# A change to a kernel

A Trainium2 kernel in raw Bass. Each change is traced through the code before it is run; then its result is given, and at the end why.

## The inputs

From the reference program:

~~~python
D_MODEL = 1024
BATCH = 1
SEQ = 128
DEPTH = 2
DEC_BATCH = 1
DEC_SEQ = 256
PAST_LEN = 128
GRID_W = 64
N_MIXERS = 2
N_LAYERS_A = (DEPTH + 1) // 2
N_LAYERS_B = DEPTH // 2
HD_A = 64
H_A = D_MODEL // (2 * HD_A)
H_B = 16
HD_B = D_MODEL // H_B
NA_KH = 8
NA_KW = 16
ROPE_BASE = 10000.0
N_GROUPS = 4
EXP_PER_GROUP = 8
N_EXPERTS = N_GROUPS * EXP_PER_GROUP
TOP_K = 2
D_EXPERT = 512
MOE_BLOCK = 128
Q_BLOCK = 128
LN_EPS = 1e-5
DEEPNORM_ALPHA = (2.0 * DEPTH) ** 0.25
DEEPNORM_BETA = (8.0 * DEPTH) ** -0.25
kernel_name = 'hybrid_diffattn_natten_hmoe_prefix_step'
_drawn_inputs = setup_inputs
def setup_inputs(seed: int = 0) -> dict:
    key = jax.random.key(seed)
    ks = jax.random.split(key, 26)
    f32 = jnp.float32
    D = D_MODEL
    def nrm(k, shape, scale):
        return jax.random.normal(k, shape, f32) * scale
    return {
        'x_prompt': nrm(ks[0], (BATCH, SEQ, D), 1.0),
        'x_sample': nrm(ks[1], (DEC_BATCH, DEC_SEQ, D), 1.0),
        'cache_a_k': nrm(ks[2], (DEC_BATCH, N_LAYERS_A, PAST_LEN, 2 * H_A, HD_A), 1.0),
        'cache_a_v': nrm(ks[3], (DEC_BATCH, N_LAYERS_A, PAST_LEN, H_A, 2 * HD_A), 1.0),
        'cache_b_k': nrm(ks[4], (DEC_BATCH, N_LAYERS_B, PAST_LEN, H_B, HD_B), 1.0),
        'cache_b_v': nrm(ks[5], (DEC_BATCH, N_LAYERS_B, PAST_LEN, H_B, HD_B), 1.0),
        'c': nrm(ks[6], (DEC_BATCH, D), 1.0),
        'c_ctx': nrm(ks[7], (D,), 1.0),
        'w_ada': nrm(ks[8], (DEPTH, D, 6 * D), 0.5 * D ** -0.5),
        'b_ada': nrm(ks[9], (DEPTH, 6 * D), 0.02),
        'ln_g': 1.0 + nrm(ks[10], (DEPTH, 2, D), 0.02),
        'ln_b': nrm(ks[11], (DEPTH, 2, D), 0.02),
        'w_qkv_a': nrm(ks[12], (N_LAYERS_A, D, 3 * D), D ** -0.5),
        'lam_a': nrm(ks[13], (N_LAYERS_A, 4, HD_A), 0.1),
        'subln_a': 1.0 + nrm(ks[14], (N_LAYERS_A, 2 * HD_A), 0.02),
        'w_o_a': nrm(ks[15], (N_LAYERS_A, D, D), DEEPNORM_BETA * D ** -0.5),
        'w_qkv_b': nrm(ks[16], (N_LAYERS_B, D, 3 * D), D ** -0.5),
        'rpb_b': nrm(ks[17], (N_LAYERS_B, H_B, 2 * NA_KH - 1, 2 * NA_KW - 1), 0.02),
        'w_o_b': nrm(ks[18], (N_LAYERS_B, D, D), DEEPNORM_BETA * D ** -0.5),
        'w_rg': nrm(ks[19], (DEPTH, D, N_GROUPS), D ** -0.5),
        'b_rg': nrm(ks[20], (DEPTH, N_GROUPS), 0.01),
        'w_re': nrm(ks[21], (DEPTH, D, N_EXPERTS), D ** -0.5),
        'b_re': nrm(ks[22], (DEPTH, N_EXPERTS), 0.01),
        'w_gate': nrm(ks[23], (DEPTH, N_EXPERTS, D, D_EXPERT), D ** -0.5),
        'w_up': nrm(ks[24], (DEPTH, N_EXPERTS, D, D_EXPERT), D ** -0.5),
        'w_down': nrm(ks[25], (DEPTH, N_EXPERTS, D_EXPERT, D), DEEPNORM_BETA * D_EXPERT ** -0.5),
    }
def setup_inputs(seed=0):
    import zlib
    import numpy as np
    out = dict(_drawn_inputs(seed))
    spreads = {}
    factors = {'cache_b_k': 6.238,
     'cache_b_v': 5.197,
     'lam_a': 8.0,
     'subln_a': 31.501,
     'rpb_b': 200.0,
     'b_rg': 54.463,
     'b_re': 64.0}
    for name, (base, spread) in spreads.items():
        noise = np.random.default_rng([zlib.crc32(name.encode()), seed]).standard_normal(out[name].shape)
        drawn = base * np.exp(spread * noise) if base else spread * noise
        out[name] = jnp.asarray(drawn.astype(out[name].dtype))
    for name, factor in factors.items():
        out[name] = (out[name] * factor).astype(out[name].dtype)
    return out
~~~

## The kernel

This version passes the check below. Parts that the changes do not touch are left out, as marked.

~~~python
from contextlib import ExitStack
import math
import numpy as np
import concourse.bass as bass
from concourse import mybir
P = 128
D = 1024
KD = D // P
NT = 3
LAYERS = 2
HEADS = 16
HD = 64
PAIRS = HEADS // 2
# ... lines 14 to 23 left out
NB = (NT * P * TOPK + NE * (BLK - 1)) // BLK
NBX = NB + 2
RING = 6
HALVES = 2
GU, DN = 4, 2
POOL_CHUNKS = (3, 5)
CH = 2048
GRID_W = 64
# ... lines 32 to 37 stand in the diff
LAM_INIT = 0.8 - 0.6 * math.exp(0.0)
WO_N = 4
BIG = 1e30
F32 = mybir.dt.float32
F32R = mybir.dt.float32r
I32 = mybir.dt.int32
ACT = mybir.ActivationFunctionType
# ... lines 45 to 52 stand in the diff
T_NACT = T_CUM + N_CUM
T_NBLK, T_NLD, T_PRE, T_N = (T_NACT + i for i in (1, 2, 3, 5))
def constants():
    c = np.zeros((P, C_N), np.float32)
# ... lines 57 to 63 stand in the diff
    c[:, C_TOK:C_TOK + NT] = p[:, None] + P * np.arange(NT)[None, :]
    t = np.arange(256)
    pos = np.stack([t // GRID_W, t % GRID_W], -1).astype(np.float32)
    quarter = HD // 4
    inv = (np.float32(10000.0) ** (-np.arange(quarter, dtype=np.float32) / np.float32(quarter))).astype(np.float32)
    ang = (pos[:, :, None] * inv).reshape(2, P, 32)
    for i in range(2):
        c[:, C_ROPE + i * 64:C_ROPE + i * 64 + 32] = np.cos(ang[i])
        c[:, C_ROPE + i * 64 + 32:C_ROPE + i * 64 + 64] = np.sin(ang[i])
    q, k = p[:, None] % 64, np.arange(GRID_W)[None, :]
    start = np.clip(q - NA_KW // 2, 0, GRID_W - NA_KW)
    c[:, C_WIN:C_WIN + GRID_W] = np.where((k >= start) & (k < start + NA_KW), 0.0, -BIG)
    c[:, C_THR:C_THR + NTHR] = BLK * np.arange(NTHR)[None, :]
    c[:, C_SPARE] = TOPK * NT * P + 1 + p % BLK
    c[:, C_PIECE] = p // BLK
    for j in range(G):
        c[j, C_SEL + j * BLK:C_SEL + j * BLK + 2] = 1.0
    return c
def backbone_kernel(nc, x_prompt, x_sample, cache_a_k, cache_a_v, cache_b_k, cache_b_v, c, c_ctx,
                    w_ada, b_ada, ln_g, ln_b, w_qkv_a, lam_a, subln_a, w_o_a, w_qkv_b, rpb_b, w_o_b,
                    w_rg, b_rg, w_re, b_re, w_gate, w_up, w_down, consts,
                    y_prompt, y_sample, new_a_k, new_a_v, new_b_k, new_b_v):
    ctx = ExitStack()
    with ctx:
# ... lines 88 to 92 left out
        def sem(name):
            return ctx.enter_context(nc.semaphore(name))
        def sem2(name):
            return [sem(f"{name}_{l}") for l in range(LAYERS)]
        cst = sb("cst", [P, C_ZERO])
# ... lines 98 to 101 left out
        condr = sb("condr", [P, 2, KD])
# ... lines 103 to 116 left out
        rsum = sb("rsum", [P, 2 * HEADS])
# ... lines 118 to 129 left out
        (ring,) = overlay([("ring", [P, 2 * RING, CH], F32)])
        raw = ring[:, 0:RING, :]
        sb("raw_region", [P, RING * CH])
# ... lines 133 to 135 left out
        sb("large_region", [P, 2 * RING * CH])
        rope, t1 = overlay([("rope", [P, 4, 512], F32), ("t1", [P, D], F32)])
        (btab,) = overlay([("btab", [P, HEADS * BM * GRID_W], F32)])
        yo, xs, xg, sg, hp, hm, _, mst, mbias = overlay([
            ("yo", [P, WD], F32), ("xs", [P, KD, BLK], F32), ("xg", [P, WD], F32),
            ("sg", [P, FW], F32), ("hp", [P, FW], F32), ("hm", [P, G, BLK], F32),
            ("small_gap", [P, 3136 - (WD + KD * BLK + WD + 3 * FW)], F32), ("mst", [P, 2, 512], F32),
            ("mbias", [G, 2, 512], F32)])
        sb("small_region", [P, 6144])
        hTf = hT[:, :, :].rearrange("p k n -> p (k n)")
        prob = [hTf[:, 768 * i:768 * (i + 1)].rearrange("p (h n) -> p h n", h=2) for i in range(2)]
        probT = [hTf[:, 768 * (2 + i):768 * (3 + i)].rearrange("p (h n) -> p h n", h=2) for i in range(2)]
        oT = qT
# ... lines 149 to 155 stand in the diff
            return ps_t[:, 1024 * t:1024 * (t + 1)]
        ident = cst[:, C_ID:C_ID + P]
        ones = cst[:, C_ONE:C_ONE + P]
        tri = cst[:, C_TRI:C_TRI + P]
# ... lines 160 to 166 stand in the diff
        st_free = sem("st_free")
        cond_rdy = sem("cond_rdy")
        mt_ps, mt_rdy, hp_act, hp_dve = sem("mt_ps"), sem("mt_rdy"), sem("hp_act"), sem("hp_dve")
        mbias_ld = sem("mbias_ld")
        mblk_saved = [sem(f"mblk_saved{i}") for i in range(2)]
        mblk_ev = sem("mblk_ev")
# ... lines 173 to 179 stand in the diff
        qkv_done, qkv_ev = sem2("qkv_done"), sem2("qkv_ev")
        wo_done = sem2("wo_done")
        roped = sem("roped")
        qk_ps, qT_ev, kT_ev = sem2("qk_ps"), sem2("qT_ev"), sem2("kT_ev")
        sc_done, negm_rdy, exp_done, comb_done = sem2("sc_done"), sem2("negm_rdy"), sem2("exp_done"), sem2("comb_done")
        pT_done, pT_ev, pv_done, o_ev, o_rdy = sem2("pT_done"), sem2("pT_ev"), sem2("pv_done"), sem2("o_ev"), sem2("o_rdy")
        oT_ps, oT_rdy = sem2("oT_ps"), sem2("oT_rdy")
        xm_rdy, xmod_w, xT_ps, xT_rdy = sem2("xm_rdy"), sem2("xmod_w"), sem2("xT_ps"), sem2("xT_rdy")
# ... lines 188 to 190 left out
        moe_land = [[sem(f"moe_land{l}_{i}") for i in range(RING)] for l in range(LAYERS)]
# ... lines 192 to 195 left out
        pool_steps, sp_steps = sem("pool_steps"), sem("sp_steps")
        sq_done, sq_rdy, hn_rdy = sem("sq_done"), sem("sq_rdy"), sem("hn_rdy")
        yg_ld = [[sem(f"yg_ld{l}_{t}") for t in range(NT)] for l in range(LAYERS)]
        x_rdy, y_half, nmr_rdy = sem2("x_rdy"), sem2("y_half"), sem("nmr_rdy")
        h_last, y_out = sem("h_last"), sem("y_out")
# ... lines 201 to 226 left out
        def wait_chunk(eng, n):
            eng.wait_ge(st_land[n % RING], 16 * (n // RING + 1))
        def table(eng, col, lo, hi):
            return eng.value_load(tabi[0:1, bass.ds(col, 1)] if not isinstance(col, int) else tabi[0:1, col:col + 1],
# ... lines 231 to 240 left out
        def _(sp):
            def load_ada(i, k):
                n = ada_chunk(i, k)
                lo = (i % 3) * CH
                sp.wait_ge(st_free, n + 1)
                if k == 0:
                    sp.dma_start(mbias[:, i % 2, :], b_ada[i // 3, lo:lo + CH].rearrange("(j n) -> j n", j=G))\
                        .then_inc(mbias_ld, 16)
                sp.dma_start(raw[:, n % RING, :], w_ada[i // 3].rearrange("(p k) n -> p k n", k=KD)[:, k, lo:lo + CH])\
                    .then_inc(st_land[n % RING], 16)
            for k in range(KD):
                load_ada(0, k)
            for l in range(LAYERS):
                wq = w_qkv[l].rearrange("a (k p) n -> p (a k) n", k=KD)
                for cidx in range(12):
                    n = qkv_chunk(l, cidx)
                    g, ck = cidx // 4, cidx % 4
                    sp.wait_ge(st_free, n + 1)
                    if l and cidx < RING:
                        wait_apart(sp, sp_steps, *taken(0, n % RING, n_blk))
                    sp.dma_start(raw[:, n % RING, :].rearrange("p (k n) -> p k n", k=2),
                                 wq[:, 2 * ck:2 * ck + 2, g * D:(g + 1) * D]).then_inc(st_land[n % RING], 16)
# ... lines 263 to 266 left out
                for c in range(WO_N):
                    n = WO0[l] + c
                    sp.wait_ge(st_free, n + 1)
                    sp.dma_start(raw[:, n % RING, :].rearrange("p (k n) -> p k n", k=2),
                                 wo[:, 2 * c:2 * c + 2, :]).then_inc(st_land[n % RING], 16)
# ... lines 272 to 274 left out
                def load(i, e, freed):
                    base = ((i + 1) % HALVES) * RING
                    landed = i * 16
                    for s in range(RING):
                        if isinstance(i, int):
                            last = MOE0[l] - 1 - (MOE0[l] - 1 - s) % RING if i else MOE0[l] - 1 - (KD if l == 0 else 0)
                            sp.wait_ge(st_free, RING + last + 1)
                            if i:
                                sp.wait_ge(moe_land[l][s], landed)
                        else:
                            wait_apart(sp, sp_steps, *taken(l, s, freed))
                            sp.wait_ge(moe_land[l][s], landed)
                        dst = ring[:, base + s:base + s + 1, :] if isinstance(i, int) else ring[:, bass.ds(base + s, 1), :]
                        if s < GU:
                            src = (w_gate, w_up)[s % 2][l, bass.ds(e, 1)]
                            src = src.rearrange("a (p k) n -> p (a k) n", k=KD)[:, 4 * (s // 2):4 * (s // 2) + 4, :]
                            dst = dst.rearrange("p a (k n) -> p (a k) n", k=4)
                        else:
                            src = w_down[l, bass.ds(e, 1)]
                            src = src.rearrange("a (c m p) n -> p (a c) m n", c=2, m=2)[:, s - GU, :, :]
                            dst = dst.rearrange("p a (m n) -> p (a m) n", m=2)
                        sp.dma_start(dst, src).then_inc(moe_land[l][s], 16)
# ... lines 297 to 299 left out
                for i in range(2):
                    load(i, picks[i], None)
# ... lines 302 to 304 left out
                with sp.Fori(2, n_load) as i:
                    load(i, table(sp, T_LIST + i, 0, NE - 1), table(sp, T_CUM + i, 0, NB))
                landed = n_load * 16
                for s in range(RING):
                    wait_apart(sp, sp_steps, moe_land[l][s], landed)
                for s in range(RING):
# ... lines 311 to 313 left out
                    sp.dma_start(ypair[:, 2 * t:2 * t + 2, :],
                                 ybuf[0:2 * NT * P, :].rearrange("(s t p) d -> p t s d", s=TOPK, p=P)[:, t])\
                        .then_inc(yg_ld[l][t], 16)
            for t in range(NT):
                sp.wait_ge(x_rdy[1], t + 1)
                dst = y_prompt[0] if t == 0 else y_sample[0, (t - 1) * P:t * P, :]
                sp.dma_start(dst, x[:, t, :]).then_inc(y_out, 16)
            sp.wait_ge(y_out, 16 * NT)
# ... lines 322 to 332 stand in the diff
                for cnd in range(2):
                    for i, vec in enumerate((3 * stage + 1, 3 * stage)):
                        pool.dma_start(modb[:, 2 * cnd + i, :], rows(l, cnd, vec)).then_inc(mod_ld, 16)
            def load_gates(l, stage):
                dst = modb if stage else lnb
                for cnd in range(2):
                    pool.dma_start(dst[:, cnd, :], rows(l, cnd, 3 * stage + 2)).then_inc(lnb_ld, 16)
            def load_affine(l, stage):
                dst = modb if stage else lnb
                for i, w in enumerate((ln_g, ln_b)):
                    pool.dma_start(dst[:, 2 + i, :], w[l, stage:stage + 1, :].to_broadcast([P, D])).then_inc(lnb_ld, 16)
            def chain(ins):
                pool.drain()
# ... lines 346 to 365 stand in the diff
                pool.wait_ge(qkv_ev[l], 9)
                pool.dma_start(nv[0, 0].rearrange("t h d -> t (h d)"), qkv[:, 0, 2 * D:3 * D]).then_inc(out_done, 16)
# ... lines 368 to 377 stand in the diff
                    s0, ss, r = sums[:, t % 2, 0, 4 * half:4 * half + 4], sqs[:, half, :], hrs[:, half, :]
                    pool.wait_ge(exp_done[l], 4 * q + 4)
                    chain(pool.tensor_scalar(hvar[:, :], s0, EPS, None, ALU.mult))
                    chain(pool.tensor_tensor(hvar[:, :], hvar[:, :], s0, ALU.mult))
                    pool.wait_ge(sq_rdy, q + 1)
                    if q >= 2:
                        pool.wait_ge(o_ev[l], q - 1)
# ... lines 385 to 416 left out
                def gather(b):
                    later = not isinstance(b, int)
                    pool.tensor_copy(idx[:, :], toki[:, bass.ds(b, 1)] if later else toki[:, b:b + 1])\
                        .then_inc(idx_rdy[l], 1)
                    wait_apart(pool, pool_steps, idx_rdy[l], b + 1)
                    pool.indirect_dma_start(out=xg[:, :], out_offset=None, in_=xmod.rearrange("r (j w) -> (r j) w", j=G),
                                            in_offset=bass.IndirectOffsetOnAxis(ap=idx[:, 0:1], axis=0))\
                        .then_inc(gath[l], 16)
                def store(b):
                    wait_apart(pool, pool_steps, yo_rdy[l], b + 2)
                    pool.tensor_copy(idy[:, :], rowi[:, bass.ds(b, 1)] if not isinstance(b, int) else rowi[:, b:b + 1])\
                        .then_inc(idy_rdy[l], 1)
                    wait_apart(pool, pool_steps, idy_rdy[l], b + 1)
                    pool.indirect_dma_start(out=ybuf.rearrange("r (j w) -> (r j) w", j=G),
                                            out_offset=bass.IndirectOffsetOnAxis(ap=idy[:, 0:1], axis=0),
# ... lines 432 to 446 left out
                if l == 0:
                    pool.wait_ge(x_rdy[0], NT)
            pool.wait_ge(out_done, 16 * 4)
        @block.scalar
        def _(act):
            small = 0
            def load(dst, src):
# ... lines 454 to 465 stand in the diff
            for r in range(P // 16):
                load(subc[16 * r:16 * (r + 1), :], subln_a[0].rearrange("(b k) -> b k", k=KD))
            def take_ada(i):
                act.wait_ge(st_free, RING + ada_chunk(i, KD - 1) + 1)
                if i == 2 or i == 5:
                    act.wait_ge(mt_ps, 1 + i // 5)
                if i > 2:
                    act.wait_ge(mblk_saved[i % 2], 32 * ((i - 1) // 2))
                act.activation(mst[:, i % 2, :], ps[:, ADA_BANK[i], :], ACT.Copy).then_inc(mblk_ev, 1)
                if i:
                    act.wait_ge(mblk_ev, i + 1)
                    lo = (i % 3) * CH
                    for c in range(2):
                        act.dma_start(mdram[i // 3, c, lo:lo + CH].rearrange("(j n) -> j n", j=G), mst[c:P:BLK, i % 2, :])\
                            .then_inc(mblk_saved[i % 2], 16)
# ... lines 481 to 483 left out
            def take_h(t, k):
                return act.activation(hT[:, k, t * P:(t + 1) * P], tile_ps(t)[:, k * P:(k + 1) * P], ACT.Identity,
# ... lines 486 to 492 left out
            def load_wr(dst, src):
                act.dma_start(dst, src).then_inc(ld_wr, 16)
            for l in range(LAYERS):
# ... lines 496 to 500 left out
                load_wr(br[:, l, 0:NG], b_rg[l:l + 1, :].to_broadcast([P, NG]))
                load_wr(br[:, l, NG:], b_re[l:l + 1, :].to_broadcast([P, NE]))
            act.wait_ge(lam_rdy, 1)
            act.activation(lam[:, 2:4], lam[:, 0:2], ACT.Exp).then_inc(lam_rdy, 1)
            def take_transposed(dst, done, ready, tiles=range(NT)):
                for t in tiles:
                    act.wait_ge(done, t + 1)
                    act.activation(dst[:, :, t * P:(t + 1) * P], tile_ps(t).rearrange("p (k n) -> p k n", k=KD),
                                   ACT.Copy).then_inc(ready, 1)
            for l in range(LAYERS):
# ... lines 511 to 515 left out
                for g in range(3):
                    for t in range(NT):
                        if t < NT - 1:
                            act.wait_ge(qkv_done[l], 2 * g + t + 1)
                        else:
                            act.wait_ge(st_free, RING + qkv_chunk(l, 4 * g + 3) + 1)
                        act.activation(qkv[:, t, g * D:(g + 1) * D], tile_ps(t), ACT.Copy).then_inc(qkv_ev[l], 1)
# ... lines 523 to 589 left out
                        act.activation(x[:, t, :], x[:, t, :], ACT.Identity, bias=nmr[:, t:t + 1], scale=rstd[:, t:t + 1])\
                            .then_inc(h_rdy[1], 1)
        @block.tensor
        def _(pe):
            mm = nc.tensor.matmul
            pe.sem_inc(st_free, RING)
            for l in range(LAYERS):
                pe.sem_inc(gu_used[l], 2)
# ... lines 598 to 613 stand in the diff
            def by_run(a, k):
                return a[:, k * P:(k + 1) * P]
            def transpose_tiles(src, ready, done, rows=by_stride, tiles=range(NT), least=NT):
                for t in tiles:
                    pe.wait_ge(ready, min(t + 1, least))
                    for k in range(KD):
                        ins = nc.tensor.transpose(tile_ps(t)[:, k * P:(k + 1) * P], rows(src(t), k), ident)
                    ins.then_inc(done, 1)
            def project(lhs, nk, k0, slot, last, tile_done):
                for kk in range(nk):
                    k = k0 + kk
                    for t in range(NT):
                        for hf in range(2):
                            ins = mm(ps[:, 2 * t + hf, :], lhs[:, k, t * P:(t + 1) * P],
                                     raw[:, slot, kk * D + hf * 512:kk * D + (hf + 1) * 512],
                                     start=(k == 0), stop=(k == KD - 1))
# ... lines 630 to 640 stand in the diff
                    ins = nc.tensor.transpose(ps[:, bank, kk * P:(kk + 1) * P], mst[:, i, kk * P:(kk + 1) * P], ident)
                ins.then_inc(mt_ps, 1)
            pe.wait_ge(mblk_ev, 1)
            turn_mod(0, 7)
            for l in range(LAYERS):
                if l == 0:
                    pe.wait_ge(hp_act, KD)
                    pe.wait_ge(hp_dve, KD)
                else:
                    pe.wait_ge(mblk_ev, 6)
                    transpose_tiles(lambda t: x[:, t, :], h_rdy[l], hT_ps[l], by_run, range(2))
                    pe.wait_ge(h_last, 1)
                    transpose_tiles(lambda t: x[:, t, :], h_rdy[l], hT_ps[l], by_run, (2,), 2)
                    pe.wait_ge(hp_act, 3 * KD + KD // 2)
                    pe.wait_ge(hp_dve, KD + KD // 2)
                for g in range(3):
                    if g:
                        pe.wait_ge(qkv_ev[l], 3 * g)
                    for ck in range(4):
                        n = qkv_chunk(l, 4 * g + ck)
                        wait_chunk(pe, n)
                        project(hT, 2, 2 * ck, n % RING, ck == 3, qkv_done[l])
                        if l == 0:
                            if g == 2 and ck in (0, 2):
# ... lines 665 to 683 stand in the diff
                    bq, bk = 4 + 2 * (j % 2), 5 + 2 * (j % 2)
                    if j >= 2:
                        pe.wait_ge(qT_ev[l], j - 1)
                        pe.wait_ge(kT_ev[l], j - 1)
                    for t in range(NT):
                        ins = nc.tensor.transpose(ps[:, bq, t * P:(t + 1) * P], qkv[:, t, j * P:(j + 1) * P], ident)
                    ins.then_inc(qk_ps[l], 1)
                    kin = [qkv[:, 0, D + j * P:D + (j + 1) * P], kctx[:, j * P:(j + 1) * P],
                           qkv[:, 1, D + j * P:D + (j + 1) * P], qkv[:, 2, D + j * P:D + (j + 1) * P]]
                    for i in range(4):
                        ins = nc.tensor.transpose(ps[:, bk, i * P:(i + 1) * P], kin[i], ident)
# ... lines 695 to 702 left out
                def scores(u):
# ... lines 704 to 707 left out
                    for h in range(2):
                        ins = mm(ps[:, 2 * (u % 2) + h, 0:keys[t]],
                                 qT[HD * h:HD * (h + 1), j, t * P:(t + 1) * P],
                                 kT[HD * h:HD * (h + 1), j, key0[t]:key0[t] + keys[t]], start=True, stop=not biased)
                    if biased:
                        m0 = (2 - 2 * (t - 1)) * GRID_W
                        for h in range(2):
                            at = (2 * j + h) * BM * GRID_W + m0
                            ins = mm(ps[:, 2 * (u % 2) + h, P:keys[t]], ident, btab[:, at:at + ROWS * GRID_W],
                                     start=False, stop=True)
                    ins.then_inc(sc_done[l], 1)
                def transpose_prob(u):
# ... lines 720 to 723 left out
                    for h in range(maps):
                        for i in range(nk):
                            ins = nc.tensor.transpose(ps[:, 4 + (u % 2 if l == 0 else h), i * P:(i + 1) * P],
                                                      prob[u % 2][:, h, i * P:(i + 1) * P], ident)
                    ins.then_inc(pT_done[l], 1)
                def attend(u):
# ... lines 730 to 735 left out
                    for h in range(maps):
                        lo = j * P + h * w
                        for i in range(nk):
                            ins = mm(tile_ps(3)[:, lo:lo + w], probT[u % 2][:, h, i * P:(i + 1) * P], values(t, i, lo, lo + w),
# ... lines 740 to 756 left out
                def wo_tile(t):
                    for c in range(WO_N):
# ... lines 759 to 761 left out
                        for kk in range(2):
                            k = 2 * c + kk
                            for hf in range(2):
                                ins = mm(ps[:, 2 * t + hf, :], oT[:, k, t * P:(t + 1) * P],
                                         raw[:, n % RING, kk * D + hf * 512:kk * D + (hf + 1) * 512],
                                         start=(k == 0), stop=(k == KD - 1))
                        if t == NT - 1:
                            ins.then_inc(st_free, 1)
                        elif c == WO_N - 1:
                            ins.then_inc(wo_done[l], 1)
                def turn_x(t):
                    transpose_tiles(lambda t: o[:, t, :], xm_rdy[l], xT_ps[l], by_run, (t,))
                w36 = NG + NE
                def logits(t):
                    pe.wait_ge(xT_rdy[l], t + 1)
                    for k in range(KD):
                        ins = mm(ps[:, 6 if t else 7, t * w36:(t + 1) * w36], qT[:, k, t * P:(t + 1) * P], wr[:, l, k, :],
# ... lines 779 to 798 left out
                mm(ps[0:NE, 3, P:P + NE], ones[0:1, 0:NE], rt[0:1, 1400:1400 + NE], start=True, stop=True)
                mm(ps[0:NE, 3, P + NE:P + NE + 1], rt[0:1, 1400:1400 + NE], ones[0:1, 0:1], start=True, stop=True)\
# ... lines 801 to 803 left out
                for t in range(NT):
                    for i in range(t + 1):
                        mm(ps[:, 7, t * NE:(t + 1) * NE], tri if i == t else ones, a_all[:, i, :],
                           start=(i == 0), stop=(i == t))
                for t in range(NT):
                    ins = mm(ps[0:NE, 5, 0:1], a_all[:, t, :], ones[:, 0:1], start=(t == 0), stop=(t == NT - 1))
# ... lines 810 to 812 left out
                mm(ps[0:NE, 4, 0:2], rt[0:NE, 1440:1440 + NE], rt[0:NE, 600:602], start=True, stop=True)
                mm(ps[:, 4, 2:3], ones[0:NE, :], rt[0:NE, 601:602], start=True, stop=True)
                mm(ps[:, 3, 0:NE], rt[0:NE, 640:768], rt[0:NE, 1440:1440 + NE], start=True, stop=True).then_inc(rt_pe[l], 1)
                waves(7, 8)
                pe.wait_ge(rt_dve[l], 4)
                mm(ps[0:1, 2, T_LIST:T_LIST + NE], cst[0:NE, C_TOK:C_TOK + 1], rt[0:NE, 800:832], start=True, stop=True)
                mm(ps[0:1, 2, T_CUM:T_CUM + N_CUM], rt[0:NE, 600:601], rt[0:NE, 2304:2304 + N_CUM], start=True, stop=True)
                mm(ps[0:1, 2, T_NACT:T_NACT + 1], rt[0:NE, 601:602], ones[0:NE, 0:1], start=True, stop=True)
                mm(ps[0:1, 2, T_NBLK:T_NBLK + 1], rt[0:NE, 600:601], ones[0:NE, 0:1], start=True, stop=True)\
# ... lines 822 to 825 left out
                for i in range(2 * NT):
                    ins = mm(ps[:, 1, 0:NBX], rt[:, 2400 + i * P:2400 + (i + 1) * P],
# ... lines 828 to 832 left out
                def gate_up(b, slot, landed):
                    pe.wait_ge(xs_rdy[l], b + 1)
                    for half in range(2):
# ... lines 836 to 838 left out
                        for kk in range(4):
                            k = 4 * half + kk
                            for j in range(G):
                                at = kk * DE + j * FW
                                ins = mm(ps[j * BLK:(j + 1) * BLK, 1, 0:W].rearrange("p (a n) -> p a n", a=2), xs[:, k, :],
                                         w[:, :, at:at + FW], start=(k == 0), stop=(k == KD - 1))
                        ins.then_inc(gu_used[l], 1)
                def transpose_h(b):
                    pe.wait_ge(hp_rdy[l], b + 1)
                    nc.tensor.transpose(ps[:, 3, 0:P], hp[:, :], ident).then_inc(ht_done[l], 1)
                def down(b, slot, landed):
                    pe.wait_ge(hm_rdy[l], b + 1)
                    pe.wait_ge(yo_rdy[l], b + 1)
                    for c in range(2):
                        pe.wait_ge(moe_land[l][GU + c], landed)
                        for q in range(2):
                            for j in range(G):
                                ins = mm(ps[j * BLK:(j + 1) * BLK, 5, 0:WD], hm[:, 2 * c + q, :],
# ... lines 857 to 859 left out
                with pe.Fori(0, n_act // HALVES) as pair:
                    for half in range(HALVES):
# ... lines 862 to 865 left out
                        with pe.Fori(first, end) as b:
                            gate_up(b, (1 - half) * RING, landed)
                            transpose_h(b)
                            down(b, (1 - half) * RING, landed)
        @block.vector
        def _(dve):
# ... lines 872 to 882 left out
                dve.drain()
            def take_h(t, k):
                c = min(t, 1)
                v.tensor_scalar(hT[:, k, t * P:(t + 1) * P], tile_ps(t)[:, k * P:(k + 1) * P], modT[:, 1, c, k:k + 1],
                                modT[:, 0, c, k:k + 1], ALU.mult, ALU.add).then_inc(hp_dve, 1)
            dve.wait_ge(mt_ps, 1)
            take_mod(7)
# ... lines 890 to 896 stand in the diff
            chain(v.tensor_scalar(subc[:, :], subc[:, :], 1.0 - LAM_INIT, None, ALU.mult))
            dve.wait_ge(lam_rdy, 2)
            chain(v.tensor_tensor(lam[:, 0:1], lam[:, 2:3], lam[:, 3:4], ALU.subtract))
            chain(v.tensor_scalar(lam[:, 0:1], lam[:, 0:1], -1.0, -LAM_INIT, ALU.mult, ALU.add))
            def rsqrt(r, a, tmp, pol):
                chain(v.tensor_scalar(r.bitcast(I32), a.bitcast(I32), -0.5, float(0x5F3759DF), ALU.mult, ALU.add))
                chain(v.tensor_tensor(tmp, r, r, ALU.mult))
# ... lines 904 to 917 left out
            def layer_norm_rows(l):
                dve.wait_ge(lnb_ld, 64 * (2 * l + 1))
                for t in range(NT):
# ... lines 921 to 923 left out
                    else:
                        dve.wait_ge(st_free, RING + MOE0[l] - (KD if l == 0 else 0))
                    chain(v.tensor_tensor(t1[:, :], tile_ps(t), lnb[:, 0 if t == 0 else 1, :], ALU.mult))
# ... lines 927 to 960 left out
            def finish(t):
                chain(v.scalar_tensor_tensor(t1[:, :], x[:, t, :], mv[:, t, 0:1], modb[:, 2, :], ALU.subtract, ALU.mult))
                v.scalar_tensor_tensor(x[:, t, :], t1[:, :], rstd[:, t:t + 1], modb[:, 3, :], ALU.mult, ALU.add)\
                    .then_inc(x_rdy[1], 1)
                dve.drain()
            for l in range(LAYERS):
                if l == 0:
                    for g in range(2):
                        dve.wait_ge(qkv_ev[l], 3 * (g + 1))
                        for t in range(1, NT):
                            hv = qkv[:, t, g * D:(g + 1) * D].rearrange("p (h a b j) -> p h a b j", a=2, b=2, j=16)\
                                .rearrange("p h a b j -> p (h a) b j")
                            tb = C_ROPE + (t - 1) * 64
                            cosb = cst[:, tb:tb + 32].unsqueeze(1).to_broadcast([P, HEADS, 32])\
                                .rearrange("p h (a j) -> p h a j", a=2)
                            sinb = cst[:, tb + 32:tb + 64].unsqueeze(1).to_broadcast([P, HEADS, 32])\
                                .rearrange("p h (a j) -> p h a j", a=2)
                            x1, x2 = (hv[:, :, b, :].rearrange("p (h a) j -> p h a j", a=2) for b in range(2))
                            tmp = [rope[:, i, :].rearrange("p (h a j) -> p h a j", h=HEADS, a=2) for i in range(4)]
                            v.tensor_tensor(tmp[0], x1, cosb, ALU.mult)
                            v.tensor_tensor(tmp[1], x2, sinb, ALU.mult)
                            v.tensor_tensor(tmp[2], x2, cosb, ALU.mult)
                            chain(v.tensor_tensor(tmp[3], x1, sinb, ALU.mult))
                            v.tensor_tensor(x1, tmp[0], tmp[1], ALU.subtract)
# ... lines 985 to 998 stand in the diff
                def maxima(u):
                    t, j = u // PAIRS, u % PAIRS
                    n = keys[t]
                    sc = ps[:, 2 * (u % 2):2 * (u % 2) + 2, :]
                    dve.wait_ge(sc_done[l], u + 1)
                    v.tensor_reduce(negm[:, u % 2, :], sc[:, :, 0:n], AX, ALU.max, negate=True).then_inc(negm_rdy[l], 1)
                def combine(u):
# ... lines 1006 to 1017 left out
                def take_o(q):
                    t, half = q // 2, q % 2
                    n = HEADS // 4 if l == 0 else HEADS // 2
# ... lines 1021 to 1034 left out
                    v.tensor_tensor(o[:, t, half * 512:(half + 1) * 512].rearrange("p (h d) -> p h d", h=n),
                                    ps[:, 6 + half, :].rearrange("p (h d) -> p h d", h=n),
                                    scale.unsqueeze(2).to_broadcast([P, n, 512 // n]), ALU.mult)
# ... lines 1038 to 1067 left out
                if l == 0:
                    for t in range(NT):
                        dve.wait_ge(oT_ps[l], t + 1)
                        v.tensor_tensor(oT[:, :, t * P:(t + 1) * P], tile_ps(t).rearrange("p (k n) -> p k n", k=KD),
                                        subc[:, :].unsqueeze(2).to_broadcast([P, KD, P]), ALU.mult).then_inc(oT_rdy[l], 1)
# ... lines 1073 to 1079 left out
                iota = cst[:, C_IOTA:C_IOTA + P]
                def b3(a, n):
                    return a.unsqueeze(2).to_broadcast([P, NT, n])
                def iota3(n):
                    return iota[:, 0:n].unsqueeze(1).to_broadcast([P, NT, n])
# ... lines 1085 to 1109 left out
                chain(v.scalar_tensor_tensor(seen.rearrange("p (g n) -> p g n", g=NG),
                                             one_row(1336, NG).unsqueeze(2).to_broadcast([1, NG, EPG]), -BIG,
# ... lines 1112 to 1123 left out
                chain(v.tensor_tensor(lg[:, 1:], ps[:, 6, 36:NT * 36].rearrange("p (t n) -> p t n", t=NT - 1),
                                      br[:, l, :].unsqueeze(1).to_broadcast([P, NT - 1, 36]), ALU.add))
# ... lines 1126 to 1131 left out
                for t in range(NT):
                    chain(v.tensor_tensor(e4[:, t], e4[:, t], oneg[:, t, :].unsqueeze(2).to_broadcast([P, NG, EPG]), ALU.mult))
                    chain(v.tensor_tensor(e4[:, t], e4[:, t], pen[:, t, :].unsqueeze(2).to_broadcast([P, NG, EPG]), ALU.add))
# ... lines 1135 to 1145 left out
                chain(v.tensor_scalar(rt[0:NE, 608:608 + NTHR], cst[0:NE, C_THR:C_THR + NTHR], cnt, None, ALU.is_lt))
                chain(v.tensor_reduce(rt[0:NE, 600:601], rt[0:NE, 608:608 + NTHR], AX, ALU.add))
                v.tensor_copy(rt[0:NE, 601:602], rt[0:NE, 608:609])
                v.tensor_scalar(rt[0:NE, 640:768], cst[0:NE, C_ONE:C_ONE + P], rt[0:NE, 600:601], None, ALU.mult)
# ... lines 1150 to 1161 left out
                chain(v.tensor_tensor(sp_, sp_, col(768, NE).unsqueeze(1).to_broadcast([P, NT, NE]), ALU.add))
# ... lines 1163 to 1172 left out
                for k in range(TOPK):
                    v.tensor_scalar(rowf.rearrange("p (t k) -> p t k", k=TOPK)[:, :, k], cst[:, C_TOK:C_TOK + NT],
                                    1.0 + k * NT * P, None, ALU.add)
                dve.drain()
                for i in range(2 * NT):
                    v.tensor_scalar(col(2400 + i * P, P), cst[:, C_POS:C_POS + P], sf[:, 6 + i:7 + i], None, ALU.is_equal)
# ... lines 1179 to 1198 left out
                chain(v.tensor_scalar(half, empty, cst[:, C_SPARE:C_SPARE + 1], None, ALU.mult))
                chain(v.tensor_tensor(half, half, val, ALU.add))
                chain(v.tensor_scalar(rowi[:, :], half, float(G), cst[:, C_PIECE:C_PIECE + 1], ALU.mult, ALU.add))
# ... lines 1202 to 1204 left out
                v.tensor_scalar(toki[:, :], val, cst[:, C_PIECE:C_PIECE + 1], None, ALU.add).then_inc(tok_rdy[l], 1)
# ... lines 1206 to 1238 left out
                if l == 0:
# ... lines 1240 to 1249 left out
                    for t in range(NT):
                        scale_rows(t, modb)
                        dve.sem_inc(x_rdy[l], 1)
# ... lines 1253 to 1259 left out
_INS = ['x_prompt', 'x_sample', 'cache_a_k', 'cache_a_v', 'cache_b_k', 'cache_b_v', 'c', 'c_ctx', 'w_ada', 'b_ada',
        'ln_g', 'ln_b', 'w_qkv_a', 'lam_a', 'subln_a', 'w_o_a', 'w_qkv_b', 'rpb_b', 'w_o_b', 'w_rg', 'b_rg', 'w_re',
# ... lines 1262 to 1264 left out
def kernel(**inputs):
# ... lines 1266 to 1271 left out
    for name in _INS:
        a = _np.ascontiguousarray(inputs[name])
        arrays[f"in_{name}_dram"] = a
        args.append(nc.dram_tensor(f"in_{name}_dram", a.shape, _mybir.dt.from_np(a.dtype), kind="ExternalInput").ap())
    a = constants()
    arrays["in_consts_dram"] = a
    args.append(nc.dram_tensor("in_consts_dram", a.shape, _mybir.dt.from_np(a.dtype), kind="ExternalInput").ap())
    for i, shape in enumerate(_OUTS):
        args.append(nc.dram_tensor(f"out_{i}_dram", shape, _mybir.dt.float32, kind="ExternalOutput").ap())
# ... lines 1281 to 1283 left out
~~~

## The check

Each version is built for the chip and then run in the instruction-level simulator with its race detector on. The run must end, and the outputs must be finite and agree with the reference within bounds. A version can fail by a data race, a semaphore race, a deadlock, NaN or inf, wrong values, a read of memory that it has not written, or a refusal by the build. The simulator fills memory that was never written with NaN and refuses most reads of bytes that still belong to an earlier tile.

## Change 1, to the kernel above

~~~diff
--- before.py
+++ after.py
@@ -32,6 +32,7 @@
 NA_KH, NA_KW = 8, 16
 ROWS = 256 // GRID_W
 BM = 6
+BREP = 8
 SCALE = HD ** -0.5
 ALPHA = (2.0 * LAYERS) ** 0.25
 EPS = 1e-5
@@ -45,8 +46,8 @@
 ALU = mybir.AluOpType
 AX = mybir.AxisListType.X
 NTHR = NT * P // BLK
-C_ID, C_POS, C_FLIP, C_TRI, C_ONE, C_IOTA, C_TOK, C_ROPE, C_WIN, C_THR, C_SPARE, C_PIECE, C_SEL, C_ZERO = np.cumsum(
-    [0, P, P, P, P, P, P, NT, 2 * 2 * 32, GRID_W, NTHR, 1, 1, P]).tolist()
+C_ID, C_POS, C_TRI, C_ONE, C_IOTA, C_TOK, C_ROPE, C_WIN, C_THR, C_SPARE, C_PIECE, C_SEL, C_ZERO = np.cumsum(
+    [0, P, P, P, P, P, NT, 2 * 2 * 32, GRID_W, NTHR, 1, 1, P]).tolist()
 C_N = C_ZERO + P
 N_CUM = NE + 2
 T_LIST, T_CUM = 0, NE
@@ -57,7 +58,6 @@
     p = np.arange(P)
     c[p, C_ID + p] = 1.0
     c[:, C_POS:C_POS + P] = p[None, :] % BLK
-    c[p, C_FLIP + (p // 64) * 64 + 63 - p % 64] = 1.0
     c[:, C_TRI:C_TRI + P] = p[:, None] < p[None, :]
     c[:, C_ONE:C_ONE + P] = 1.0
     c[:, C_IOTA:C_IOTA + P] = p[None, :]
@@ -149,7 +149,6 @@
         lnb = kT[:, :, :].rearrange("p k n -> p (k n)").rearrange("p (v d) -> p v d", v=4)
         rt = kT[:, :, :].rearrange("p k n -> p (k n)")
         ypair = qkv[:, :, :].rearrange("p t n -> p (t n)").rearrange("p (s d) -> p s d", d=D)
-        hank = o[:, :, :].rearrange("p t n -> p (t n)")
         ps_t = ctx.enter_context(nc.psum_tensor("ps", [P, 8 * 512], F32))
         ps = ps_t[:, :].rearrange("p (b n) -> p b n", b=8)
         def tile_ps(t):
@@ -160,7 +159,7 @@
         mdram = nc.dram_tensor("mdram", (LAYERS, 2, 6 * D), F32).ap()
         xmod = nc.dram_tensor("xmod", (NT * P, D), F32).ap()
         ybuf = nc.dram_tensor("ybuf", (TOPK * NT * P + BLK, D), F32).ap()
-        bpad = nc.dram_tensor("bpad", (2, HEADS * BM, P), F32).ap()
+        bpad = nc.dram_tensor("bpad", (2, HEADS * BM, BREP, P), F32).ap()
         ld_small = sem("ld_small")
         ld_x, ld_wr, cond_zero, lnc_ld = sem("ld_x"), sem("ld_wr"), sem("cond_zero"), sem("lnc_ld")
         st_land = [sem(f"st_land{i}") for i in range(RING)]
@@ -173,7 +172,8 @@
         mod_ld, mod_used, lnb_ld = sem("mod_ld"), sem("mod_used"), sem("lnb_ld")
         lam_rdy = sem("lam_rdy")
         pad_zero, pad_done = sem("pad_zero"), sem("pad_done")
-        hank_ld, flip_done, flip_used = sem("hank_ld"), sem("flip_done"), sem("flip_used")
+        bias_ld, bias_rdy = sem("bias_ld"), sem("bias_rdy")
+        ld_cond, ld_cst = sem("ld_cond"), sem("ld_cst")
         out_done = sem("out_done")
         ctx_ld = sem2("ctx_ld")
         h_rdy, hT_ps, hT_rdy = sem2("h_rdy"), sem2("hT_ps"), sem2("hT_rdy")
@@ -322,11 +322,13 @@
         @block.gpsimd
         def _(pool):
             for hf in range(2):
-                pool.dma_start(bpad[hf], consts[0:HEADS * BM, C_ZERO:C_ZERO + P]).then_inc(pad_zero, 16)
+                pool.dma_start(bpad[hf], consts[0:HEADS * BM, C_ZERO:C_ZERO + P].unsqueeze(1)
+                               .to_broadcast([HEADS * BM, BREP, P])).then_inc(pad_zero, 16)
             pool.wait_ge(pad_zero, 32)
             for hf in range(2):
-                pool.dma_start(bpad[hf].rearrange("(h m) n -> h m n", m=BM)[:, :, 48:48 + 2 * NA_KW - 1],
-                               rpb_b[0, :, 5 - hf:5 - hf + BM, :]).then_inc(pad_done, 16)
+                for r in range(BREP):
+                    pool.dma_start(bpad[hf].rearrange("(h m) r n -> h m r n", m=BM)[:, :, r, 48:48 + 2 * NA_KW - 1],
+                                   rpb_b[0, :, 5 - hf:5 - hf + BM, :]).then_inc(pad_done, 16)
             def rows(l, cnd, vec):
                 return mdram[l, cnd:cnd + 1, vec * D:(vec + 1) * D].to_broadcast([P, D])
             def load_mod(l, stage):
@@ -346,20 +348,21 @@
                 return ins
             for l in range(LAYERS):
                 ck, cv = ((cache_a_k, cache_a_v), (cache_b_k, cache_b_v))[l]
+                if l == 0:
+                    pool.wait_ge(st_free, RING + KD)
                 pool.dma_start(kctx[:, :], ck[0, 0].rearrange("t h d -> t (h d)")).then_inc(ctx_ld[l], 16)
                 pool.dma_start(vctx[:, :], cv[0, 0].rearrange("t h d -> t (h d)")).then_inc(ctx_ld[l], 16)
                 if l == 1:
-                    for r in range(2):
-                        if r:
-                            pool.wait_ge(flip_done, 6)
-                        for hf in range(2):
-                            src = bass.AP(tensor=bpad.tensor, offset=(hf * HEADS * BM + r * 8 * BM) * P,
-                                          ap=[[1, 64], [P, 8 * BM], [1, GRID_W]])
-                            if r == 0 and hf == 0:
-                                pool.wait_ge(pad_done, 32)
-                                pool.wait_ge(x_rdy[0], NT)
-                            pool.dma_start(hank[64 * hf:64 * hf + 64, :].rearrange("p (a n) -> p a n", n=GRID_W),
-                                           src).then_inc(hank_ld, 16)
+                    pool.wait_ge(pad_done, 32 * BREP)
+                    pool.wait_ge(x_rdy[0], NT)
+                    pool.wait_ge(mblk_saved[0], 64)
+                    pool.wait_ge(mblk_saved[1], 96)
+                    for hf in range(2):
+                        for qh in range(BREP):
+                            src = bass.AP(tensor=bpad.tensor, offset=hf * HEADS * BM * BREP * P + 63 - 8 * qh,
+                                          ap=[[P - 1, 8], [BREP * P, HEADS * BM], [1, GRID_W]])
+                            q0 = 64 * hf + 8 * qh
+                            pool.dma_start(btab[q0:q0 + 8, :].rearrange("p (a n) -> p a n", n=GRID_W), src)                                .then_inc(bias_ld, 16)
                 nk, nv = ((new_a_k, new_a_v), (new_b_k, new_b_v))[l]
                 pool.wait_ge(qkv_ev[l], 6)
                 pool.dma_start(nk[0, 0].rearrange("t h d -> t (h d)"), qkv[:, 0, D:2 * D]).then_inc(out_done, 16)
@@ -368,10 +371,6 @@
                 if l == 0:
                     pool.wait_ge(mblk_saved[0], 32)
                     pool.wait_ge(mblk_saved[1], 32)
-                else:
-                    pool.wait_ge(x_rdy[0], NT)
-                    pool.wait_ge(mblk_saved[0], 64)
-                    pool.wait_ge(mblk_saved[1], 96)
                 load_mod(l, 1)
                 def head_norm(q):
                     t, half = q // 2, q % 2
@@ -454,12 +453,12 @@
                 nonlocal small
                 act.dma_start(dst, src).then_inc(ld_small, 16)
                 small += 16
-            load(condr[:, 0, :], c_ctx.rearrange("(p k) -> p k", k=KD))
-            load(condr[:, 1, :], c[0].rearrange("(p k) -> p k", k=KD))
-            load(cst[:, :], consts[:, 0:C_ZERO])
+            act.dma_start(condr[:, 0, :], c_ctx.rearrange("(p k) -> p k", k=KD)).then_inc(ld_cond, 16)
+            act.dma_start(condr[:, 1, :], c[0].rearrange("(p k) -> p k", k=KD)).then_inc(ld_cond, 16)
+            act.dma_start(cst[:, :], consts[:, 0:C_ZERO]).then_inc(ld_cst, 16)
             act.dma_start(x[:, 0, :], x_prompt[0]).then_inc(ld_x, 16)
             act.dma_start(x[:, 1:3, :], x_sample[0].rearrange("(t p) d -> p t d", p=P)).then_inc(ld_x, 16)
-            act.wait_ge(ld_small, small)
+            act.wait_ge(ld_cond, 32)
             act.wait_ge(cond_zero, 1)
             act.activation(cond[:, :, 0:2].rearrange("p k c -> p c k"), condr[:, :, :], ACT.Silu).then_inc(cond_rdy, 1)
             load(lamb[:, :], lam_a.rearrange("a f d -> a (f d)").to_broadcast([P, 4 * HD]))
@@ -598,16 +597,17 @@
                 pe.sem_inc(dn_used[l], 2)
             pe.wait_ge(cond_rdy, 1)
             def ada_wave(i, k):
-                if k == 0:
+                if k == 2:
                     pe.wait_ge(mbias_ld, 16 * (i + 1))
+                if k == KD - 1:
                     for j in range(G):
                         mm(ps[j * BLK:(j + 1) * BLK, ADA_BANK[i], :], cst[0:G, C_SEL + j * BLK:C_SEL + (j + 1) * BLK],
-                           mbias[:, i % 2, :], start=True, stop=False)
+                           mbias[:, i % 2, :], start=False, stop=False)
                 n = ada_chunk(i, k)
                 wait_chunk(pe, n)
                 for j in range(G):
                     ins = mm(ps[j * BLK:(j + 1) * BLK, ADA_BANK[i], :], cond[:, k, :],
-                             raw[:, n % RING, j * 512:(j + 1) * 512], start=False, stop=(k == KD - 1))
+                             raw[:, n % RING, j * 512:(j + 1) * 512], start=(k == 0), stop=(k == KD - 1))
                 ins.then_inc(st_free, 1)
             def by_stride(a, k):
                 return a.rearrange("p (c k) -> p k c", k=KD)[:, k, :]
@@ -630,11 +630,13 @@
                         if tile_done is not None and last and kk == nk - 1 and t < NT - 1:
                             ins.then_inc(tile_done, 1)
                 ins.then_inc(st_free, 1)
-            pe.wait_ge(ld_x, 32)
-            for t in range(NT):
-                for k in range(KD):
-                    nc.tensor.transpose(tile_ps(t)[:, k * P:(k + 1) * P], by_run(x[:, t, :], k), ident)
             for k in range(KD):
+                if k == KD // 2 + 1:
+                    pe.wait_ge(ld_cst, 16)
+                    pe.wait_ge(ld_x, 32)
+                    for t in range(NT):
+                        for b in range(KD):
+                            nc.tensor.transpose(tile_ps(t)[:, b * P:(b + 1) * P], by_run(x[:, t, :], b), ident)
                 ada_wave(0, k)
             def turn_mod(i, bank):
                 for kk in range(4):
@@ -665,19 +667,11 @@
                                 pe.wait_ge(mblk_ev, 2 + ck // 2)
                             for i, kk in waves_of(4 * g + ck):
                                 ada_wave(i, kk)
-                    if l == 1 and g < 2:
-                        pe.wait_ge(hank_ld, 32 * (g + 1))
-                        for i in range(6):
-                            f = 6 * g + i
-                            if f >= 2:
-                                pe.wait_ge(flip_used, f - 1)
-                            mm(ps[:, 6 + f % 2, :], cst[:, C_FLIP:C_FLIP + P], hank[:, i * 512:(i + 1) * 512],
-                               start=True, stop=True).then_inc(flip_done, 1)
                 if l == 0:
                     pe.wait_ge(roped, 4)
                     pe.wait_ge(mblk_ev, 5)
                 else:
-                    pe.wait_ge(flip_used, 12)
+                    pe.wait_ge(bias_rdy, 12)
                 pe.wait_ge(qkv_ev[l], 9)
                 pe.wait_ge(ctx_ld[l], 32)
                 for j in range(PAIRS):
@@ -890,7 +884,7 @@
             dve.sem_inc(mt_rdy, 1)
             for k in range(KD):
                 take_h(0, k)
-            dve.wait_ge(ld_small, 16 * (4 + P // 16))
+            dve.wait_ge(ld_small, 16 * (1 + P // 16))
             lv = lamb[:, :].rearrange("p (a b d) -> p a b d", a=2, b=2)
             chain(v.tensor_tensor(lv[:, :, 0, :], lv[:, :, 0, :], lv[:, :, 1, :], ALU.mult))
             v.tensor_reduce(lam[:, 0:2], lv[:, :, 0, :], AX, ALU.add).then_inc(lam_rdy, 1)
@@ -985,14 +979,11 @@
                             v.tensor_tensor(x2, tmp[2], tmp[3], ALU.add).then_inc(roped, 1)
                             dve.drain()
                 else:
-                    dve.wait_ge(mblk_saved[0], 64)
-                    dve.wait_ge(mblk_saved[1], 96)
+                    dve.wait_ge(bias_ld, 32 * BREP)
                     for f in range(12):
-                        dve.wait_ge(flip_done, f + 1)
-                        v.tensor_tensor(btab[:, f * 512:(f + 1) * 512].rearrange("p (a n) -> p a n", n=GRID_W),
-                                        ps[:, 6 + f % 2, :].rearrange("p (a n) -> p a n", n=GRID_W),
-                                        cst[:, C_WIN:C_WIN + GRID_W].unsqueeze(1).to_broadcast([P, 8, GRID_W]),
-                                        ALU.add).then_inc(flip_used, 1)
+                        part = btab[:, f * 512:(f + 1) * 512].rearrange("p (a n) -> p a n", n=GRID_W)
+                        v.tensor_tensor(part, part, cst[:, C_WIN:C_WIN + GRID_W].unsqueeze(1).to_broadcast([P, 8, GRID_W]),
+                                        ALU.add).then_inc(bias_rdy, 1)
                 for j in range(PAIRS):
                     dve.wait_ge(qk_ps[l], 2 * j + 2)
                     v.tensor_copy(kT[:, j, :], ps[:, 5 + 2 * (j % 2), :]).then_inc(kT_ev[l], 1)
~~~

### Trace

1. Hunks in order.
   - `BREP = 8` is new.
   - `C_FLIP` leaves the offset list and `constants()`; the alias `hank` of `o` goes.
   - `bpad` grows to (2, 96, 8, 128).
   - `hank_ld`, `flip_done`, `flip_used` become `bias_ld`, `bias_rdy`; `ld_cond`, `ld_cst` are new.
   - Pool zeroes and fills eight replicas, waits on `st_free` before the layer 0 context loads, and at layer 1 writes `btab` by 16 DMAs. Three waits move up from before `load_mod`.
   - ACT splits its first loads over `ld_cond` and `ld_cst`.
   - PE: `ada_wave` adds the bias at k = 7, the x transposes move to k = 5, the flips go, and the attention gate is `bias_rdy`.
   - DVE: the `ld_small` target becomes 16·9, and the window mask is added to `btab` in place.

2. Constants. Thirteen names face the list 0, five P, NT, 128, 64, NTHR, 1, 1, P, thirteen entries. C_TOK lands at 640 after five blocks, C_ROPE NT later, C_WIN 128 later, C_SEL 1 after C_PIECE, C_ZERO P after that. Each name has the width its writer uses. `cst` is loaded with `consts[:, 0:C_ZERO]`, so its width follows. No printed line still uses `C_FLIP` or `hank`.

3. Replica fill. The zero source is [96, 8, 128] by broadcast and `bpad[hf]` is the same shape; repeating a DMA source is permitted. Pool waits for 32 on `pad_zero` before the fill, so the overlapping write is ordered. Each fill has destination (16, 6, 31) and source `rpb_b[0, :, 5-hf:11-hf, :]`, also (16, 6, 31). Sixteen fills of 16 give 256 = 32·BREP. Replicas are disjoint, so the fills need no order among themselves.

4. Source addresses of the `btab` load. The element is hf·98304 + 63 − 8qh + 127·q' + 1024·a + n. Since 127·q' = 128·q' − q', this is replica q', column 63 − (8qh + q') + n. For q = 0 the columns run 63..126; for q = 63 they run 0..63. Neither leaves the 128-column row. The largest address is 98304 + 63 + 889 + 97280 + 63 = 196599, below 196608. The old path put `bpad` column p + n in `hank` row p and flipped p to 63 − p, giving 63 − q + n: the same value. Column a·64 + n matches old f·512 with 48 rows per r. The destination view [8, 96, 64] takes partitions from its leading dim only, as the Trainium skill's SBUF page demands. Values and bounds agree.

5. Does the DMA into `btab` overwrite bytes still in use? `btab` is 16·6·64 = 6144 columns, the whole of `small_region`, so it shares bytes with `rope`/`t1`, the expert buffers, `mst` and `mbias`.
   - `mst`: saves for i = 1, 3, 5 give `mblk_saved[1]` 96 and i = 2, 4 give `mblk_saved[0]` 64, exactly the two pool waits. `take_ada(5)` waits `mt_ps` 2, so the second turn's PE read of `mst` is also behind them.
   - `mbias`: its last read is in `ada_wave(5, 7)`, before the `st_free` increment that `take_ada(5)` awaits.
   - `t1` and expert buffers: `x_rdy[0]` reaches NT only after the third `scale_rows(t, modb)` on DVE. The body of `scale_rows` and the expert tail are left out. The printed layer 1 DVE code goes next to `bias_ld`, with no `t1` access between.
   - The old DVE write drew its order after pool's work from this same pool position, via `hank_ld`.
   The three printed waits cover the uses that can be seen.

6. `bias_ld` and `bias_rdy`. Sixteen DMAs raise `bias_ld` to 256 and DVE waits for 256, the full total, so no partial count can satisfy it. DVE adds twelve disjoint 512-column pieces and PE waits for `bias_rdy` 12. In-place full overlap with equal patterns is elementwise, and both SBUF inputs start at partition 0. The waits removed from DVE come back through pool's order before the DMAs.

7. Removed PE flips. They held banks 6 and 7, which the qk transposes use next. Layer 1 projections use banks 0–5, covered by `qkv_ev[l]` 9. Earlier ada results are covered by `mblk_ev` 6 at the layer 1 start. The old flips wrote banks 6 and 7 earlier than the first remaining write, which still stands behind the `hp_act` and `hp_dve` waits at the layer 1 start and behind `bias_rdy` 12, so no needed wait is lost. Pool's layer 1 path waits only on layer 0 events, so no cycle forms.

8. Bias order in `ada_wave`. Now k = 0 has start=True in each of G quadrants, and the bias at k = 7 accumulates. The PSUM page states that `first_mm` clears the bank in the quadrants written, so j = 1 does not clear j = 0. The sum is unchanged apart from rounding.
   Can load i+1 meet the wait for 16·(i+1) on `mbias_ld`, now at k = 2? Chunk (i+1, 0) has number at least n(i,2) + 6. Its load waits `st_free` ≥ n + 1, which less RING is n − 5 ≥ n(i,2) + 1 consumed chunks. PE has then passed the k = 2 wait.
   Reuse of `mbias[i % 2]` by i+2 needs chunk (i,7) consumed, at least nine chunks below. Closed.

9. Early PE work. Waves 0–4 use `cond` and raw chunks only. At k = 5 PE waits `ld_cst` and `ld_x`, then transposes into banks 0–5; wave 0's bank must lie outside those, since the old order ran wave 0 over held transposes. `cst` first enters a matmul at k = 7. Consumers of the transposes wait on `mt_ps`, which comes later.

10. ACT and DVE start. `ld_cond` totals 32 from two loads, both waited for. `ld_small` now counts `lamb` and eight `subc` loads, 9·16 = 144, the new DVE target. DVE's `cst` reads follow PE events after `ld_cst`. ACT issues all these loads before it blocks.

11. Context loads at layer 0 wait for `st_free` 14, that is chunks 0–7 consumed. PE wave 0 needs nothing from pool in the printed lines, so this only delays. `load_mod(1, 1)` still follows the moved waits.

12. Weighing. No fault was followed to a failure. The riskiest new access is the DMA write of `btab` over shared bytes; `pool.wait_ge(x_rdy[0], NT)` with the two `mblk_saved` waits closes it, apart from the hidden `scale_rows` and expert tail. The `mbias_ld` wait is tight but ordered. The forecast is a pass.

Verdict before the run: it passes the check (chance of passing: 86 in 100).

### Result

The version passed the check. It also gave the right result on a Trainium2 chip.

## Why change 1 passed

A near version was refused by the build:

~~~text
ValueError: I-1037: neuron-cc cannot compile the DMA traced at kernel.py:362. Its source access pattern on bpad is [[-1, 64], [128, 48], [1, 64]] ([step, count] in elements, after Bass reshaped it to match the other side), starting at element 63. Dim 0 has a step of -1, and only a later dim may step backwards through DRAM. Issue one DMA for each step of dim 0, or copy in forward order and reorder afterwards (a matmul with a flipped identity reverses the partitions of finite values).
  line 1269, in kernel: r = _run(nc, [arrays], core_ids=[0])
~~~

From that version to this one (the hunks that bear on the fault; one other is left out):

~~~diff
--- before.py
+++ after.py
@@ -33,4 +33,5 @@
 ROWS = 256 // GRID_W
 BM = 6
+BREP = 8
 SCALE = HD ** -0.5
 ALPHA = (2.0 * LAYERS) ** 0.25
@@ -159,5 +160,5 @@
         xmod = nc.dram_tensor("xmod", (NT * P, D), F32).ap()
         ybuf = nc.dram_tensor("ybuf", (TOPK * NT * P + BLK, D), F32).ap()
-        bpad = nc.dram_tensor("bpad", (2, HEADS * BM, P), F32).ap()
+        bpad = nc.dram_tensor("bpad", (2, HEADS * BM, BREP, P), F32).ap()
         ld_small = sem("ld_small")
         ld_x, ld_wr, cond_zero, lnc_ld = sem("ld_x"), sem("ld_wr"), sem("cond_zero"), sem("lnc_ld")
@@ -322,9 +323,11 @@
         def _(pool):
             for hf in range(2):
-                pool.dma_start(bpad[hf], consts[0:HEADS * BM, C_ZERO:C_ZERO + P]).then_inc(pad_zero, 16)
+                pool.dma_start(bpad[hf], consts[0:HEADS * BM, C_ZERO:C_ZERO + P].unsqueeze(1)
+                               .to_broadcast([HEADS * BM, BREP, P])).then_inc(pad_zero, 16)
             pool.wait_ge(pad_zero, 32)
             for hf in range(2):
-                pool.dma_start(bpad[hf].rearrange("(h m) n -> h m n", m=BM)[:, :, 48:48 + 2 * NA_KW - 1],
-                               rpb_b[0, :, 5 - hf:5 - hf + BM, :]).then_inc(pad_done, 16)
+                for r in range(BREP):
+                    pool.dma_start(bpad[hf].rearrange("(h m) r n -> h m r n", m=BM)[:, :, r, 48:48 + 2 * NA_KW - 1],
+                                   rpb_b[0, :, 5 - hf:5 - hf + BM, :]).then_inc(pad_done, 16)
             def rows(l, cnd, vec):
                 return mdram[l, cnd:cnd + 1, vec * D:(vec + 1) * D].to_broadcast([P, D])
@@ -351,14 +354,14 @@
                 pool.dma_start(vctx[:, :], cv[0, 0].rearrange("t h d -> t (h d)")).then_inc(ctx_ld[l], 16)
                 if l == 1:
-                    pool.wait_ge(pad_done, 32)
+                    pool.wait_ge(pad_done, 32 * BREP)
                     pool.wait_ge(x_rdy[0], NT)
                     pool.wait_ge(mblk_saved[0], 64)
                     pool.wait_ge(mblk_saved[1], 96)
-                    for r in range(2):
-                        for hf in range(2):
-                            src = bass.AP(tensor=bpad.tensor, offset=(hf * HEADS * BM + r * 8 * BM) * P + 63,
-                                          ap=[[-1, 64], [P, 8 * BM], [1, GRID_W]])
-                            dst = btab[64 * hf:64 * hf + 64, r * 8 * BM * GRID_W:(r + 1) * 8 * BM * GRID_W]
-                            pool.dma_start(dst.rearrange("p (a n) -> p a n", n=GRID_W), src).then_inc(bias_ld, 16)
+                    for hf in range(2):
+                        for qh in range(BREP):
+                            src = bass.AP(tensor=bpad.tensor, offset=hf * HEADS * BM * BREP * P + 63 - 8 * qh,
+                                          ap=[[P - 1, 8], [BREP * P, HEADS * BM], [1, GRID_W]])
+                            q0 = 64 * hf + 8 * qh
+                            pool.dma_start(btab[q0:q0 + 8, :].rearrange("p (a n) -> p a n", n=GRID_W), src)                                .then_inc(bias_ld, 16)
                 nk, nv = ((new_a_k, new_a_v), (new_b_k, new_b_v))[l]
                 pool.wait_ge(qkv_ev[l], 6)
@@ -976,5 +980,5 @@
                             dve.drain()
                 else:
-                    dve.wait_ge(bias_ld, 64)
+                    dve.wait_ge(bias_ld, 32 * BREP)
                     for f in range(12):
                         part = btab[:, f * 512:(f + 1) * 512].rearrange("p (a n) -> p a n", n=GRID_W)
~~~

The easiest place to break was the load that fills `btab` reversed without the flip matmuls. Row q of each half needs bias columns starting at 63 − q, so a direct copy steps backwards from partition to partition.

The near version wrote that literally: `ap=[[-1, 64], [P, 8 * BM], [1, GRID_W]]` at offset 63. The build refused it; the message prints exactly that pattern and states the rule: "Dim 0 has a step of -1, and only a later dim may step backwards through DRAM". The rule comes from the message.

This version stores each row in eight replicas and reads `ap=[[P - 1, 8], [BREP * P, HEADS * BM], [1, GRID_W]]`. Dim 0 steps forward by 127: one replica on, one column back. Partition q' of group `qh` therefore starts at replica q', column 63 − 8·qh − q'. Over all groups the starts run from 63 down to 0. The furthest element is 196599 of 196608, so all reads stay inside `bpad`.

The counts follow: sixteen fills give `pool.wait_ge(pad_done, 32 * BREP)`, 256, and sixteen loads give `dve.wait_ge(bias_ld, 32 * BREP)`, also 256. The shared bytes of `btab` are guarded by the `x_rdy[0]` and `mblk_saved` waits before the loads.

The trace in hindsight. The forecast was right. Step 4 decided it, with correct addresses, though it did not ask whether dim 0 may step backwards, the rule the near version broke.

False words:
- Step 7, "waits only on layer 0 events": after the bias loads pool runs `pool.wait_ge(qkv_ev[l], 6)` with l = 1; the claim holds only for waits before them.
- Step 9, "first enters a matmul at k = 7": the transposes at k = 5 already read `ident`, a slice of `cst`, after `ld_cst`.
- Step 10, "ACT issues all these loads before it blocks": `act.wait_ge(ld_cond, 32)` precedes the `lamb` and `subc` loads.

Steps 5 (`scale_rows`, expert tail) and 9 (wave 0's bank) leaned on left-out lines; the pass reports no fault there on the run made, in the simulator or on the chip.

To carry over. When a reversal by matmul is replaced by a strided DMA from DRAM, check that dim 0 of the source pattern steps forward. If replicas supply the reversal, recompute the start of every row, the furthest element and each semaphore total.
